# A change to a kernel

A Trainium2 kernel in raw Bass. Each change is traced through the code before it is run; then its result is given, and at the end why.

## The inputs

From the reference program:

~~~python
D_MODEL = 1024
BATCH = 1
SEQ = 512
DEPTH = 1
GDN_HEADS = 8
GDN_DK = 128
GDN_DV = 128
GDN_CONV = 4
CHUNK = 64
SC_WIDTH = D_MODEL
SC_CONV = 3
D_FF_RAW = (8 * D_MODEL + 2) // 3
D_FF = (D_FF_RAW + 255) // 256 * 256
EPS = 1e-6
N_MOD = 6
QK_W = GDN_HEADS * GDN_DK
V_W = GDN_HEADS * GDN_DV
QKV_W = 2 * QK_W + V_W
Q_OFF = 0
K_OFF = Q_OFF + QK_W
V_OFF = K_OFF + QK_W
Z_OFF = V_OFF + V_W
A_OFF = Z_OFF + V_W
BETA_OFF = A_OFF + GDN_HEADS
SCB_OFF = BETA_OFF + GDN_HEADS
SCC_OFF = SCB_OFF + SC_WIDTH
SCX_OFF = SCC_OFF + SC_WIDTH
GA_OFF = SCX_OFF + SC_WIDTH
GB_OFF = GA_OFF + D_MODEL
IN_COLS = GB_OFF + D_MODEL
DEPTH_2 = 2
N_MIXERS = 4
NORM_EPS = 1e-6
ROPE_THETA = 10000.0
HEAD_DIM = 64
NEG_INF = -1e30
POOL_WINDOWS = (2, 4, 8, 16)
POOL_GROUP = D_MODEL // len(POOL_WINDOWS)
DIFF_HEADS = D_MODEL // (2 * HEAD_DIM)
DIFF_SUBLN_EPS = 1e-5
Q_BLOCK = 128
LRU_WIDTH = D_MODEL
LRU_BLOCKS = D_MODEL // HEAD_DIM
LRU_BLOCK_DIM = LRU_WIDTH // LRU_BLOCKS
LRU_CONV = 4
def setup_inputs(seed=0):
    out = dict(first_inputs(seed))
    for name, value in second_inputs(seed + 1).items():
        if name != "x":
            out[name + "_2"] = value
    return out
def setup_inputs(seed=0):
    import zlib
    import numpy as np
    out = dict(_drawn_inputs(seed))
    spreads = {}
    factors = {'norm1_w': 6.455,
     'gdn_norm_w': 64.0,
     'norm2_w': 64.0,
     'diff_lam_q1_2': 4.619,
     'diff_lam_k1_2': 3.298,
     'diff_lam_k2_2': 2.911,
     'ffn_conv_b_2': 4.737,
     'gdn_a_log': 3.138}
    for name, (base, spread) in spreads.items():
        noise = np.random.default_rng([zlib.crc32(name.encode()), seed]).standard_normal(out[name].shape)
        drawn = base * np.exp(spread * noise) if base else spread * noise
        out[name] = jnp.asarray(drawn.astype(out[name].dtype))
    for name, factor in factors.items():
        out[name] = (out[name] * factor).astype(out[name].dtype)
    return out
~~~

## The kernel

This version passes the check below. Parts that the changes do not touch are left out, as marked.

~~~python
from contextlib import ExitStack
import numpy as np
import concourse.bass as bass
from concourse import mybir
F32, F32R, I32 = mybir.dt.float32, mybir.dt.float32r, mybir.dt.int32
ALU = mybir.AluOpType
ACT = mybir.ActivationFunctionType
AX_X = mybir.AxisListType.X
MULT, ADD, SUB = ALU.mult, ALU.add, ALU.subtract
P = 128
T = 512
D = 1024
KD = D // P
NC = T // P
H = 8
FF = 2816
KF = FF // P
UPS = KF // 2
RING = 4
WINDOWS = (2, 4, 8, 16)
EDGE = WINDOWS[-1] // 2
LEVELS = 6
EPS = 1e-6
SUBLN_EPS = 1e-5
LAM_INIT = 0.8 - 0.6 * float(np.exp(-0.3))
Q0, K0, V0, Z0 = 0, D, 2 * D, 3 * D
AB0 = 4 * D
SCB0 = AB0 + 2 * H
SCC0, SCX0 = SCB0 + D, SCB0 + 2 * D
GA0, GB0 = SCB0 + 3 * D, SCB0 + 4 * D
SH1, SC1, G1, SH2, SC2, G2, SHF, SCF = range(0, 64, 8)
V_BADA, V_BADAF, V_N1, V_N2, V_NF, V_C, V_MIX, V_PSC, V_FIN = 0, 48, 64, 72, 80, 88, 96, 112, 120
V_CONV, V_SCONV, V_GNW, V_SUB = 128, 224, 248, 249
V_FCW = (256, 384)
# ... lines 35 to 41 stand in the diff
S_HALF, S_GNW, S_PI2, S_SUB, S_LAM = 0, 1, 2, 3, 4
S_DT = 5
S_MS, S_RSTD, S_KSQ, S_KSS, S_KN = 8, 12, 16, 20, 24
S_EG, S_ELAST, S_ELEFT, S_LEFT, S_OMS, S_ON = 28, 32, 36, 40, 44, 48
S_KB, S_KBEG, S_KDEC, S_G = 52, 56, 60, 64
S_MAX, S_NEG, S_SUM, S_REC, S_L = 16, 20, 24, 28, 32
def constants():
    s, c = np.arange(P)[:, None], np.arange(P)[None, :]
    tile = np.zeros((P, C_COL + 8), np.float32)
# ... lines 51 to 53 left out
    tile[:, C_LOW:C_LOW + P] = np.where(c >= s, 0.0, FORBIDDEN)
    tile[:, C_L1:C_L1 + P] = (s % 2 == 0) & (c == s + 1)
    inv = (np.float32(10000.0) ** (-np.arange(0, 64, 2, dtype=np.float32) / np.float32(64))).astype(np.float32)
# ... lines 57 to 62 stand in the diff
        masks[:, n, :] = (s // (2 * b) == c // (2 * b)) & (s % (2 * b) < b) & (c % (2 * b) >= b)
    t = np.arange(T)
    edges = [w / (np.minimum(t + w // 2, T) - np.maximum(t - w // 2, 0)) for w in WINDOWS]
# ... lines 66 to 68 left out
    def __init__(self, n0, step=0, i=0):
        self.n0, self.step, self.i = n0, step, i
        self.slot, self.raw = n0 % RING, n0 % 2
        self.before = n0 + step * i
        self.loads = n0 // 2 + (step // 2) * i
    def ahead(self):
        return Tile(self.n0 + RING, self.step, self.i)
class Stage:
    def __init__(self, tile0, tiles, base, banks, times):
        self.tile0, self.tiles, self.base, self.banks, self.times = tile0, tiles, base, banks, times
    def tile(self, t, i):
        return Tile(self.tile0 + t, self.tiles, i) if self.times > 1 else Tile(self.tile0 + t)
    def out(self, j, i):
        b = self.banks[j]
        loop = self.banks.count(b) * i if self.times > 1 else 0
        return b, self.base[b] + self.banks[:j].count(b) + loop
    def after_first(self):
        base = [n + self.banks.count(b) for b, n in enumerate(self.base)]
# ... lines 87 to 90 left out
    def stage(self, tiles, banks, times=1):
# ... lines 92 to 97 left out
DVE_STEPS = ["g_col", "kss", "decay_arg", "g_left", "kb", "kb_decay", "lower", "u_pairs", "u0", "q_g", "qk"]
# ... lines 99 to 134 left out
def step(steps, name, h):
    return len(steps) * h + (2 + steps.index(name))
def heads(steps, h):
    return len(steps) * h + 1
def block_kernel(nc, a, out):
    stream = Stream()
    AB = stream.stage(1, [0])
    QKVZ = stream.stage(4, [1, 0, 1, 0])
    HEAD = stream.stage(8, [0, 1] * 4, H - 1)
    LAST = stream.stage(4, [0, 1] * 2)
    GATE_B = stream.stage(4, [0, 1] * 2, 2)
    GATE = stream.stage(8, [0, 1] * 4, 2)
    WO = stream.stage(4, [0, 1, 5, 6], 2)
    UP = [stream.stage(4, [0, 1, 5, 6], UPS)]
    DOWN = [stream.stage(12, [0, 1] * 2, 2)]
    POOLW = stream.stage(2, [0, 1] * 4)
    UP.append(stream.stage(4, [0, 1, 5, 6], UPS))
    DOWN.append(stream.stage(12, [0, 1] * 2, 2))
    ATT_Q = stream.stage(3, [0, 1, 0])
# ... lines 154 to 156 left out
    ATT_WO = stream.stage(1, [0, 1] * 4)
# ... lines 158 to 160 left out
    N_MIX, N_FFN, N_OUT1, N_POOL, N_FFN0, N_ATT, N_FFN1, N_OUT2 = range(8)
    SPLIT_NORMS = (N_MIX, N_FFN, N_FFN0, N_ATT, N_FFN1)
    POOL_SUMS = (N_MIX, N_FFN, N_OUT1, N_ATT, N_OUT2)
    DVE_SUMS = (N_POOL, N_FFN0, N_FFN1)
    SCALED_NORMS = (N_MIX, N_FFN, N_OUT1, N_FFN0, N_ATT, N_FFN1, N_OUT2)
    def split_base(r):
        return KD * SPLIT_NORMS.index(r)
    def scaled_base(r):
        return KD * SCALED_NORMS.index(r)
# ... lines 170 to 174 left out
    with ctx:
# ... lines 176 to 187 left out
        h_hi = sb("h_hi", [P, KD, T], F32R)
        h_lo = sb("h_lo", [P, KD, T], F32R)
        cst = sb("cst", [P, C_COL + 8])
        masks = sb("masks", [P, LEVELS, P])
        vec = sb("vec", [P, 4 * P])
        mod = sb("mod", [P, 64])
        wsc = sb("wsc", [P, 3, KD])
# ... lines 195 to 203 left out
        sq_sum = sb("sq_sum", [P, T])
        sq_tmp = sb("sq_tmp", [P, T])
        tmp = sb("tmp", [P, 6, T])
        wide = place[0]
# ... lines 208 to 213 stand in the diff
        ada0_sum = sb("ada0_sum", [P, 2 * D], at=wide + 18432 + 65536)
        ab_f = sb("ab_f", [P, T], at=wide)
        ab = [sb(f"ab{n}", [P, NC, 2 * H], at=wide + 2048 + 256 * n) for n in range(7)]
# ... lines 217 to 225 left out
        ada_w = sb("ada_w", [P, 2, KD // 2, P], at=work + 2048 * len(names))
# ... lines 227 to 255 left out
        def bank(b):
            return ps[:, b, :]
        def chunks(v):
            return v.rearrange("p (n c) -> p n c", n=NC)
        def part(v, n):
            return v[:, P * n:P * n + P]
# ... lines 262 to 265 left out
        def col4(c):
            return small[:, c:c + NC]
        def dyn(buf, m):
            if isinstance(m, int):
                return buf[:, m]
            return buf[:, bass.ds(m, 1), :].rearrange("p o t -> p (o t)")
        def col(buf, c):
            return buf[:, c:c + 1] if isinstance(c, int) else buf[:, bass.ds(c, 1)]
        def head_cols(tok, c):
            if isinstance(c, int):
                return tok[:, :, c]
            return tok[:, :, bass.ds(c, 1)].rearrange("p n o -> p (n o)")
        def sem(name):
            return ctx.enter_context(nc.semaphore(name))
        w_landed = [sem("w_landed0"), sem("w_landed1")]
        hi_ready, lo_ready = sem("hi_ready"), sem("lo_ready")
        tile_done = sem("tile_done")
        out_used = {b: sem(f"out_used{b}") for b in (0, 1, 5, 6)}
        cst_in, pack_in, x_in, ab_in = sem("cst_in"), sem("pack_in"), sem("x_in"), sem("ab_in")
        ada_in = [sem(f"ada_in{n}") for n in range(4)]
        edges_in, pos_in, lam_in_s, out_done = sem("edges_in"), sem("pos_in"), sem("lam_in_s"), sem("out_done")
        pro_pe, pro_act, pro_dve, pro_pool = sem("pro_pe"), sem("pro_act"), sem("pro_dve"), sem("pro_pool")
        x_even, x_odd = sem("x_even"), sem("x_odd")
        ada0_own, ab_act, ab_dve, ab_pe = sem("ada0_own"), sem("ab_act"), sem("ab_dve"), sem("ab_pe")
# ... lines 290 to 296 stand in the diff
        ada_land = [sem("ada_land0"), sem("ada_land1")]
        ada_own = sem("ada_own")
        sc_split, mixed, mix_hi, mix_lo = sem("sc_split"), sem("mixed"), sem("mix_hi"), sem("mix_lo")
        f_act, f_dve, f_hi, f_lo = sem("f_act"), sem("f_dve"), sem("f_hi"), sem("f_lo")
        pl_dve, pl_pool, pl_hi, pl_lo = sem("pl_dve"), sem("pl_pool"), sem("pl_hi"), sem("pl_lo")
        t_pe, t_dve, t_act, t_pool = sem("t_pe"), sem("t_dve"), sem("t_act"), sem("t_pool")
        rp_pe, rp_act, rp_dve, wo_add = sem("rp_pe"), sem("rp_act"), sem("rp_dve"), sem("wo_add")
        fin_pe, fin_act = sem("fin_pe"), sem("fin_act")
        wo_out, pl_out = sem("wo_out"), sem("pl_out")
        def rows(w):
            return w.rearrange("(k p) c -> p k c", p=P)
        w_in, w_ada, w_ada_f = rows(a["w_in"][0]), rows(a["w_ada"][0]), rows(a["w_ada_f"])
# ... lines 309 to 317 left out
        def double(engine, bufs, n):
            src, dst = bufs[0] if n == 0 else bufs[1 + (n - 1) % 2], bufs[1 + n % 2]
            back, ahead, cut = (1, 0, 1) if n == 0 else (1 << (n - 1), 1 << (n - 1), 1 << n)
            lo, hi = cut, T + 2 * EDGE - cut
# ... lines 322 to 324 left out
        def _(sp):
# ... lines 326 to 367 left out
            for t in range(2):
                tile = POOLW.tile(t, 0)
                sp.wait_ge(lo_ready, tile.before - 1)
                dst = raw[:, tile.raw].rearrange("p (g k e) c -> p (g k) (e c)", g=2, k=2)
# ... lines 372 to 380 left out
            def wo_rows(stage, i, h):
                tile = stage.tile(0, i)
                sp.wait_ge(lo_ready, tile.before - 1)
                sp.dma_start(raw[:, tile.raw], w_ao[bass.ds(h * P, P), :].rearrange("p (m c) -> p m c", c=P))\
                  .then_inc(w_landed[tile.raw], 16)
            for t, which in enumerate((1, 0, 2)):
                load(ATT_0.tile(t, 0), cols(w_qkv, P + which * D))
            with sp.Fori(0, H - 2) as i:
                wo_rows(ATT_H, i, i)
                for t, which in enumerate((1, 0, 2)):
                    load(ATT_H.tile(1 + t, i), cols(w_qkv, i * P + (which * D + 2 * P)))
# ... lines 392 to 397 left out
            sp.wait_ge(out_done, 16 * KD)
        @block.gpsimd
# ... lines 400 to 455 stand in the diff
                    add(w, w, cact[:, 1, 4 * half:4 * half + 4].unsqueeze(2).to_broadcast([P, 4, P]), MULT)
                    add(w[:, 0:2], w[:, 0:2], w[:, 2:4])
                    add(w[:, 0] if half else ada_s[:, j], w[:, 0], w[:, 1])
# ... lines 459 to 465 stand in the diff
                    if n >= 2:
                        pool.wait_ge(g_pe, step(PE_STEPS, f"y{n - 2}", h))
# ... lines 468 to 475 stand in the diff
                nc.gpsimd.tensor_tensor(col4(S_ON), col4(S_OMS), minus_half, ALU.pow).then_inc(g_pool, 1)
# ... lines 477 to 499 stand in the diff
                nc.gpsimd.tensor_tensor(col4(S_ON), col4(S_OMS), minus_half, ALU.pow).then_inc(t_pool, 1)
            def add_projection(stage, i, h):
# ... lines 502 to 507 left out
            with pool.Fori(0, H - 2) as i:
                add_projection(ATT_H, i, i)
                att_head(i + 1)
# ... lines 511 to 517 stand in the diff
            def split(tile):
                if isinstance(tile.before, int) and tile.before >= N_TILES:
                    return
                act.wait_ge(w_landed[tile.raw], 16 * tile.loads + 16)
                if tile.n0 >= RING:
                    act.wait_ge(tile_done, tile.before - 3)
                nc.scalar.activation(w_hi[:, tile.slot], raw[:, tile.raw], ACT.Copy).then_inc(hi_ready, 1)
            def next_tile(stage, t, i):
                tile = stage.tile(t, i)
                split(tile.ahead())
                act.wait_ge(tile_done, tile.before + 1)
                return stage.out(t, i)
            def normed(r, scale, shift):
# ... lines 531 to 557 stand in the diff
            act.dma_start(cst[:], a["const_tile"]).then_inc(cst_in, 16)
            act.dma_start(masks[:], a["const_masks"]).then_inc(cst_in, 16)
# ... lines 560 to 563 left out
            for first, src in ((V_BADA, by_tile(a["b_ada"][0])), (V_BADAF, by_tile(a["b_ada_f"])),
# ... lines 565 to 572 left out
                act.dma_start(pack[first % P:first % P + src.shape[0], first // P, :], src).then_inc(pack_in, 16)
# ... lines 574 to 576 left out
            for m in range(1, KD, 2):
                act.wait_ge(pro_pe, m + 1)
                nc.scalar.activation(x[:, m], bank(m), ACT.Copy).then_inc(x_odd, 1)
            act.wait_ge(pro_dve, 3)
            nc.scalar.activation(cact[:, 0], vec[:, V_C:V_C + KD], ACT.Tanh, scale=0.5).then_inc(pro_act, 1)
# ... lines 582 to 588 stand in the diff
            act.wait_ge(ab_dve, 1)
            nc.scalar.activation(ab[1][:], ab[0][:], ACT.Abs).then_inc(ab_act, 1)
            act.wait_ge(ab_act, 1)
            nc.scalar.activation(ab[1][:], ab[1][:], ACT.Exp, scale=-1.0).then_inc(ab_act, 1)
            act.wait_ge(ab_in, 32)
            nc.scalar.activation(alog[:], alog[:], ACT.Exp).then_inc(ab_act, 1)
            def conv_tap(stage, t, i, n, hh):
                b, before = stage.out(t, i)
                act.wait_ge(tile_done, stage.tile(t, i).before + 1)
                nc.scalar.activation(conv_bufs[n][:], bank(b), ACT.Copy, scale=col(vec, hh + (V_CONV + 72 + 8 * n)))\
                  .then_inc(cv_act, 1)
            def conv_tanh(stage, t, i, n, hh):
                b, before = stage.out(t, i)
                act.wait_ge(out_used[b], before + 1)
                if not (isinstance(hh, int) and hh == 0 and n == 0):
                    act.wait_ge(cv_dve, 10 * hh + 3 * n)
                nc.scalar.activation(gd["th"][:], conv_bufs[n][:], ACT.Tanh, scale=0.5).then_inc(cv_act, 1)
            def z_tile(stage, t, i, hh):
                b, before = stage.out(t, i)
                act.wait_ge(tile_done, stage.tile(t, i).before + 1)
                nc.scalar.activation(gd["z_g"][:], bank(b), ACT.Copy, scale=small[:, S_GNW:S_GNW + 1]).then_inc(cv_act, 1)
                act.wait_ge(cv_dve, 10 * hh + 9)
                nc.scalar.activation(gd["th"][:], bank(b), ACT.Tanh, scale=0.5).then_inc(out_used[b], 1)
# ... lines 612 to 614 left out
            for n in range(3):
                split(QKVZ.tile(n, 0).ahead())
                conv_tap(QKVZ, n, 0, n, 0)
                conv_tanh(QKVZ, n, 0, n, 0)
            split(QKVZ.tile(3, 0).ahead())
            z_tile(QKVZ, 3, 0, 0)
            def head(stage, i, h):
                more = stage is HEAD
                def ahead(t):
                    split(stage.tile(t, i).ahead())
# ... lines 625 to 673 left out
                nc.scalar.activation(gd["dec"][:], bank(3), ACT.Square).then_inc(g_act, 1)
                if more:
# ... lines 676 to 678 left out
                    nc.scalar.activation(dyn(ga_t, h), bank(b), ACT.Tanh, scale=0.5).then_inc(out_used[b], 1)
                after_dve("o_scale")
                nc.scalar.activation(dyn(og_hi, h), gd["low_d"][:], ACT.Copy).then_inc(g_act, 1)
# ... lines 682 to 686 left out
                else:
                    b, before = next_tile(stage, 3, i)
                    nc.scalar.activation(dyn(ga_t, h), bank(b), ACT.Tanh, scale=0.5).then_inc(out_used[b], 1)
            with act.Fori(0, H - 1) as h:
                head(HEAD, h, h)
            head(LAST, 0, H - 1)
            act.wait_ge(out_used[LAST.out(2, 0)[0]], LAST.out(2, 0)[1] + 1)
            act.wait_ge(g_dve, heads(DVE_STEPS, H))
            nc.scalar.activation(sc_hi[:], sc_out[:], ACT.Copy).then_inc(sc_split, 1)
            act.wait_ge(sc_split, 2)
            with act.Fori(0, 2) as i:
                for t in range(4):
                    b, before = next_tile(GATE_B, t, i)
                    nc.scalar.activation(dyn(gb_t, 4 * i + t), bank(b), ACT.Tanh, scale=0.5).then_inc(out_used[b], 1)
            with act.Fori(0, 2) as i:
                for m in range(4):
                    split(GATE.tile(2 * m, i).ahead())
# ... lines 704 to 712 stand in the diff
                nc.scalar.activation(tmp[:, 1], tmp[:, 0], ACT.Abs).then_inc(rp_act, 1)
                act.wait_ge(rp_act, 2)
                nc.scalar.activation(at["cos"][:], tmp[:, 1], ACT.Sin, bias=small[:, S_PI2:S_PI2 + 1], scale=-1.0)\
                  .then_inc(rp_act, 1)
            def feed_forward(f):
                base = 0 if f == 0 else 2 * UPS + 4 * UPS * (f - 1)
                with act.Fori(0, UPS) as i:
                    for j in range(2):
                        b, before = next_tile(UP[f], 2 * j, i)
                        if f == 0:
                            nc.scalar.activation(tmp[:, j], bank(b), ACT.Tanh, scale=0.5).then_inc(f_act, 1)
                        else:
                            nc.scalar.activation(tmp[:, 2 + j], bank(b), ACT.Identity,
                                                 bias=col(vec, 2 * i + (V_FCB + KF * (f - 1) + j)),
                                                 scale=col(vec, 2 * i + (V_FCW[f - 1] + KF + j))).then_inc(f_act, 1)
                            act.wait_ge(out_used[b], before + 1)
                            nc.scalar.activation(tmp[:, j], tmp[:, 2 + j], ACT.Gelu).then_inc(f_act, 1)
                        split(UP[f].tile(2 * j + 1, i).ahead())
                        b, before = UP[f].out(2 * j + 1, i)
                        act.wait_ge(out_used[b], before + 1)
# ... lines 733 to 747 stand in the diff
                act.wait_ge(pl_dve, POOL_STEP[m // 2])
                nc.scalar.activation(p_hi[:, m], pool_d[:, m], ACT.Copy, scale=col(vec, V_MIX + m)).then_inc(pl_hi, 1)
            for m in range(KD):
                b, before = POOLW.out(m, 0)
                act.wait_ge(out_used[b], before + 1)
                square(N_FFN0, m)
            for t in range(2):
                split(POOLW.tile(t, 0).ahead())
            normed_hi(N_FFN0)
# ... lines 757 to 760 left out
            def rope_tile(stage, t, j, i, n, name):
                tile = stage.tile(t, i)
                split(tile.ahead())
# ... lines 764 to 771 left out
                nc.scalar.activation(at[name][:], at["rot"][:], ACT.Copy).then_inc(rp_act, 1)
# ... lines 773 to 788 left out
            def att_head(stage, i, h, wo, nxt):
                t0, j0 = (1, KD) if wo else (0, 0)
                for q in range(NC):
# ... lines 792 to 796 left out
                    for c in range(2):
                        s = 2 * (q % 2) + c
                        e = nc.scalar.activation(prob[:, q % 2, c], bank(2 + s), ACT.Exp, bias=small[:, S_NEG + s:S_NEG + s + 1],
                                                 scale=0.125, accum_out=small[:, S_SUM + s:S_SUM + s + 1])
# ... lines 801 to 828 left out
            for m in range(KD):
                b, before = ATT_WO.out(m, 0)
                act.wait_ge(out_used[b], before + 1)
                square(N_FFN1, m)
            split(ATT_WO.tile(0, 0).ahead())
            normed_hi(N_FFN1)
# ... lines 835 to 838 left out
        def _(dve):
            def split(tile):
                if isinstance(tile.before, int) and tile.before >= N_TILES:
                    return
                dve.wait_ge(hi_ready, tile.before + 1)
                nc.vector.tensor_tensor(w_lo[:, tile.slot], raw[:, tile.raw], w_hi[:, tile.slot].bitcast(F32), SUB)\
                  .then_inc(lo_ready, 1)
            def next_tile(stage, t, i):
                tile = stage.tile(t, i)
                split(tile.ahead())
# ... lines 849 to 884 stand in the diff
                    dve.wait_ge(n_hi, split_base(r) + m + 1)
                    nc.vector.tensor_tensor(h_lo[:, m], tmp[:, 2 + m % 4], h_hi[:, m].bitcast(F32), SUB).then_inc(h_ready, 1)
                for m in range(KD):
                    if m >= 4:
                        if r == N_OUT2:
                            dve.wait_ge(fin_pe, m - 3)
                        else:
                            dve.wait_ge(h_ready, split_base(r) + m - 3)
                    nc.vector.scalar_tensor_tensor(tmp[:, 2 + m % 4], x[:, m], vec[:, gain + m:gain + m + 1], bank(3), MULT, MULT)\
                      .then_inc(n_ht, 1)
                    if r in SPLIT_NORMS and m:
                        lo(m - 1)
                if r in SPLIT_NORMS:
                    lo(KD - 1)
            nc.vector.memset(raw[:], 0.0).then_inc(pro_dve, 1)
            nc.vector.memset(small[:], 0.0).then_inc(pro_dve, 1)
            for m in range(0, KD, 2):
                dve.wait_ge(pro_pe, m + 1)
                nc.vector.tensor_copy(x[:, m], bank(m)).then_inc(x_even, 1)
# ... lines 904 to 917 left out
            for turn, n in enumerate((0, 2, 3)):
                dve.wait_ge(ada_in[n], 16)
                total = ada0_sum[:, T * n:T * n + T]
                for k in range(KD):
                    src = ada0[:, k, T * n:T * n + T]
                    if k == 0:
                        nc.vector.tensor_scalar(total, src, cact[:, 1, k:k + 1], None, MULT).then_inc(ada0_own, 1)
                    else:
                        dve.wait_ge(ada0_own, KD * turn + k)
                        nc.vector.scalar_tensor_tensor(total, src, cact[:, 1, k:k + 1], total, MULT, ADD).then_inc(ada0_own, 1)
                if turn == 1:
                    mean_squares(N_MIX)
            split(Tile(0))
            split(Tile(1))
            dve.wait_ge(pro_pe, 10)
            nc.vector.tensor_tensor(mod[:, 0:16], bank(1)[:, 0:16], vec[:, V_BADA:V_BADA + 16], ADD).then_inc(pro_dve, 1)
# ... lines 934 to 940 stand in the diff
            b, before = next_tile(AB, 0, 0)
            nc.vector.tensor_scalar(ab_f[0:2 * H], bank(b)[0:2 * H], small[0:2 * H, S_DT:S_DT + 1], None, ADD)\
# ... lines 943 to 997 left out
            for n in range(3):
                split(QKVZ.tile(n, 0).ahead())
                conv_taps(QKVZ, n, 0, n, 0)
                conv_silu(n, 0)
            split(QKVZ.tile(3, 0).ahead())
            z_silu(QKVZ, 3, 0, 0)
            def head(stage, i, h):
                more = stage is HEAD
                scx, scb = (4, 5) if more else (1, 2)
                def ahead(t):
                    split(stage.tile(t, i).ahead())
# ... lines 1009 to 1032 left out
                def own(name):
# ... lines 1034 to 1062 left out
                for n in range(NC):
                    qk = nc.vector.scalar_tensor_tensor(part(gd["qk_t"], n), part(bank(6), n), small[:, S_KN + n:S_KN + n + 1],
# ... lines 1065 to 1162 left out
            with dve.Fori(0, 2) as i:
                for t in range(4):
                    split(GATE_B.tile(t, i).ahead())
# ... lines 1166 to 1181 left out
            with dve.Fori(0, 2) as i:
                for t in range(4):
                    b, before = WO.out(t, i)
                    tile = WO.tile(t, i)
                    xm = dyn(x, 4 * i + t)
# ... lines 1187 to 1205 left out
            def feed_forward(f):
                base = 0 if f == 0 else 2 * UPS + 4 * UPS * (f - 1)
                own = 2 * UPS * (f - 1)
                with dve.Fori(0, UPS) as i:
                    for j in range(2):
# ... lines 1211 to 1227 left out
                        else:
                            dve.wait_ge(f_act, 4 * i + (base + 2 * j + 2))
                            nc.vector.tensor_tensor(gu, tmp[:, j], bank(bu), MULT).then_inc(out_used[bu], 1)
# ... lines 1231 to 1233 left out
                def down(i):
                    for m in range(4):
                        for c in range(2):
                            split(DOWN[f].tile(3 * m + c, i).ahead())
                        last = DOWN[f].tile(3 * m + 2, i)
                        dve.wait_ge(tile_done, last.before + 1)
                        b, before = DOWN[f].out(m, i)
                        xm = dyn(x, 4 * i + m)
                        if f == 0:
                            nc.vector.scalar_tensor_tensor(xm, bank(b), col(mod, 4 * i + (G2 + m)), xm, MULT, ADD)\
                              .then_inc(out_used[b], 1)
                        else:
                            nc.vector.tensor_tensor(xm, xm, bank(b), ADD).then_inc(out_used[b], 1)
                        split(last.ahead())
# ... lines 1248 to 1250 left out
                    down(0)
                    down(1)
# ... lines 1253 to 1259 stand in the diff
            nc.vector.tensor_copy(pos_f[32:33], pos_i[0:1]).then_inc(rp_dve, 1)
            nc.vector.memset(win[0][:], 0.0).then_inc(pl_dve, 1)
            token_factor(N_POOL)
# ... lines 1263 to 1265 left out
            inside = slice(EDGE, EDGE + T)
# ... lines 1267 to 1270 left out
            def less_centre(bufs, group, count):
# ... lines 1272 to 1276 left out
                nc.vector.scalar_tensor_tensor(pool_d[:, 2 * group:2 * group + 2], total[:, :, inside], 1.0 / width,
                                               bufs[0][:, :, inside], MULT, SUB).then_inc(pl_dve, 1)
                assert count + 2 == POOL_STEP[group]
            def pool_lo(group):
                for m in (2 * group, 2 * group + 1):
                    dve.wait_ge(pl_hi, m + 1)
                    nc.vector.scalar_tensor_tensor(p_lo[:, m], pool_d[:, m], vec[:, V_MIX + m:V_MIX + m + 1],
                                                   p_hi[:, m].bitcast(F32), MULT, SUB).then_inc(pl_lo, 1)
# ... lines 1285 to 1296 left out
            dve.wait_ge(n_ht, scaled_base(N_OUT1) + KD)
# ... lines 1298 to 1318 left out
            mixed_in(1)
            pool_lo(last_group)
# ... lines 1321 to 1327 stand in the diff
            feed_forward(1)
            normed_gain(N_ATT, V_MIX + KD)
# ... lines 1330 to 1335 left out
            nc.vector.scalar_tensor_tensor(small[0:1, S_SUM:S_SUM + 1], small[0:1, S_NEG:S_NEG + 1], LAM_INIT,
                                           small[0:1, S_NEG + 1:S_NEG + 2], ADD, SUB).then_inc(rp_dve, 1)
            def rope_tile(stage, t, j, i, n, name):
                split(stage.tile(t, i).ahead())
# ... lines 1340 to 1351 left out
            split(ATT_Q.tile(2, 0).ahead())
            dve.wait_ge(rp_pe, 2)
            nc.vector.tensor_copy(small[:, S_LAM:S_LAM + 1], bank(7)[:, 0:1]).then_inc(t_dve, 1)
            def att_head(stage, i, h, wo, nxt):
                t0, j0 = (1, KD) if wo else (0, 0)
                def own(name):
# ... lines 1358 to 1394 left out
                if wo:
                    split(stage.tile(0, i).ahead())
# ... lines 1397 to 1399 left out
                nc.vector.tensor_scalar(col4(S_OMS), bank(7)[:, 0:NC], SUBLN_EPS, None, ADD).then_inc(t_dve, 1)
# ... lines 1401 to 1405 left out
                nc.vector.tensor_tensor(at["ao_lo"][:], at["o_n"][:], at["ao_hi"][:].bitcast(F32), SUB).then_inc(t_dve, 1)
                if nxt:
                    split(stage.tile(t0 + 2, i).ahead())
            att_head(ATT_0, 0, 0, False, True)
            with dve.Fori(0, H - 2) as i:
# ... lines 1411 to 1413 left out
            for m in range(KD):
# ... lines 1415 to 1418 left out
                    dve.wait_ge(tile_done, ATT_WO.tile(0, 0).before + 1)
                nc.vector.tensor_tensor(x[:, m], x[:, m], bank(b), ADD).then_inc(out_used[b], 1)
# ... lines 1421 to 1427 stand in the diff
            normed_gain(N_OUT2, V_FIN)
        @block.tensor
        def _(pe):
            def open_out(out):
                b, before = out
                if not (isinstance(before, int) and before == 0):
                    pe.wait_ge(out_used[b], before)
                return b
            def term(dst, tile, k, hi, lo, first, last):
                nc.tensor.matmul(dst, w_hi[:, tile.slot, k], hi, start=first, stop=False)
                nc.tensor.matmul(dst, w_hi[:, tile.slot, k], lo, start=False, stop=False)
                return nc.tensor.matmul(dst, w_lo[:, tile.slot, k], hi, start=False, stop=last)
            def quarter(stage, t, j, i, q):
# ... lines 1441 to 1444 left out
                for k in (2 * q, 2 * q + 1):
                    last = term(bank(stage.banks[j]), tile, k, h_hi[:, k], h_lo[:, k], k == 0, k == KD - 1)
                if q == 3:
                    last.then_inc(tile_done, 1)
            def eighth(stage, t, i, k):
# ... lines 1450 to 1453 left out
                last = term(bank(stage.banks[t]), tile, k, h_hi[:, k], h_lo[:, k], k == 0, k == KD - 1)
                if k == KD - 1:
                    last.then_inc(tile_done, 1)
            def product(stage, t, i, hi, lo):
# ... lines 1458 to 1460 left out
                for k in range(KD):
                    last = term(bank(b), tile, k, hi[:, k], lo[:, k], k == 0, k == KD - 1)
                last.then_inc(tile_done, 1)
            def turn(dst, src, n_rows=P):
                return nc.tensor.transpose(dst, src, ident[0:n_rows, 0:n_rows])
            def product_group(outs, hi, lo, ready, together=KD):
# ... lines 1467 to 1471 left out
                for k in range(together):
                    pe.wait_ge(ready[0], ready[1] + k + 1)
                    for tile, b in pairs:
                        last = term(bank(b), tile, k, hi[:, k], lo[:, k], k == 0, k == KD - 1)
                        if k == KD - 1:
                            last.then_inc(tile_done, 1)
                for n, (tile, b) in enumerate(pairs):
                    for k in range(together, KD):
                        if n == 0:
                            pe.wait_ge(ready[0], ready[1] + k + 1)
                        last = term(bank(b), tile, k, hi[:, k], lo[:, k], False, k == KD - 1)
                    if together < KD:
                        last.then_inc(tile_done, 1)
            def rows_of(b, c):
                for n in range(NC):
                    t = turn(part(bank(b), n), small[:, c + n:c + n + 1].to_broadcast([P, P]))
# ... lines 1488 to 1498 stand in the diff
                    sums(r)
                pe.wait_ge(n_pool, r + 1)
                rows_of(3, S_RSTD).then_inc(n_pe, 1)
            pe.wait_ge(x_in, 16)
            pe.wait_ge(cst_in, 32)
            for m in range(KD):
                for n in range(NC):
                    t = turn(part(bank(m), n), x_tok[:, n, P * m:P * m + P])
                t.then_inc(pro_pe, 1)
            pe.wait_ge(pack_in, 16 * 17)
            pe.wait_ge(x_even, 1)
# ... lines 1510 to 1512 left out
            pe.wait_ge(x_odd, 1)
# ... lines 1514 to 1540 left out
            def head(stage, i, h, fills):
# ... lines 1542 to 1637 left out
            def feed_forward(f, r):
# ... lines 1639 to 1644 left out
                with pe.Fori(0, 2) as i:
                    for m in range(4):
                        b = open_out(DOWN[f].out(m, i))
                        for c in range(3):
# ... lines 1649 to 1651 left out
                            for k in range(min(KD, KF - KD * c)):
                                n = KD * c + k
                                last = term(bank(b), tile, k, act_hi[:, n], act_lo[:, n], n == 0, n == KF - 1)
# ... lines 1655 to 1661 left out
            for t in range(2):
                tile = POOLW.tile(t, 0)
                pe.wait_ge(lo_ready, tile.before + 1)
                for j in range(4):
                    group, half = divmod(4 * t + j, 2)
                    b = open_out(POOLW.out(4 * t + j, 0))
                    pe.wait_ge(pl_lo, 2 * group + 2)
                    for k in range(2):
                        n = 2 * group + k
                        last = term(bank(b), tile, 4 * (group % 2) + 2 * k + half, p_hi[:, n], p_lo[:, n], k == 0, k == 1)
# ... lines 1672 to 1680 left out
            def projection(stage, i, h, ms):
# ... lines 1682 to 1685 left out
                for m in ms:
                    b = open_out(stage.out(m, i))
                    last = term(bank(b), tile, m, at["ao_hi"][:], at["ao_lo"][:], True, True)
# ... lines 1689 to 1769 left out
~~~

## The check

Each version is built for the chip and then run in the instruction-level simulator with its race detector on. The run must end, and the outputs must be finite and agree with the reference within bounds. A version can fail by a data race, a semaphore race, a deadlock, NaN or inf, wrong values, a read of memory that it has not written, or a refusal by the build. The simulator fills memory that was never written with NaN and refuses most reads of bytes that still belong to an earlier tile.

## Change 1, to the kernel above

~~~diff
--- before.py
+++ after.py
@@ -35,7 +35,7 @@
 V_FCB, V_FFN = 322, 366
 PACK_ROWS = (128, 122, 126, 66)
 C_ID, C_ONE, C_LOW, C_L1, C_UP, C_COL = 0, P, 2 * P, 3 * P, 4 * P, 5 * P
-C_FREQ, C_SIGN, C_MEAN, C_ZERO = C_COL, C_COL + 1, C_COL + 2, C_COL + 4
+C_FREQ, C_SIGN, C_MEAN, C_INVD, C_ZERO = C_COL, C_COL + 1, C_COL + 2, C_COL + 3, C_COL + 4
 TWO_PI = (6.28125, 0.0019350051879882812, 3.0199157663e-07)
 FORBIDDEN = -1e4
 MAGIC = 12582912.0
@@ -57,6 +57,7 @@
     tile[:, C_FREQ] = np.tile(inv, 4)
     tile[:, C_SIGN] = np.where(np.arange(P) % 64 < 32, -1.0, 1.0)
     tile[:, C_MEAN] = 1.0 / P
+    tile[:, C_INVD] = 1.0 / D
     masks = np.zeros((P, LEVELS, P), np.float32)
     for n in range(LEVELS):
         b = 2 << n
@@ -208,6 +209,7 @@
         end = nc.sbuf_usable_end // 64 * 64
         ident, ones = cst[:, C_ID:C_ID + P], cst[:, C_ONE:C_ONE + P]
         one_col = cst[:, C_ONE:C_ONE + 1]
+        inv_d_col = cst[:, C_INVD:C_INVD + 1]
         x_tok = sb("x_tok", [P, NC, D], at=wide)
         pack = sb("pack", [P, 4, P], at=wide + 16384)
         ada0 = sb("ada0", [P, KD, 2 * D], at=wide + 18432)
@@ -290,7 +292,7 @@
         mod_ready = sem("mod_ready")
         sq_own, sq_done = sem("sq_own"), sem("sq_done")
         fsq_act, fsq_add = sem("fsq_act"), sem("fsq_add")
-        n_pe, n_dve, n_pool = sem("n_pe"), sem("n_dve"), sem("n_pool")
+        n_pe, n_dve, n_pool, sq_last = sem("n_pe"), sem("n_dve"), sem("n_pool"), sem("sq_last")
         n_t, n_ht, n_hi, h_ready = sem("n_t"), sem("n_ht"), sem("n_hi"), sem("h_ready")
         g_pe, g_dve, g_act, g_pool = sem("g_pe"), sem("g_dve"), sem("g_act"), sem("g_pool")
         cv_act, cv_dve, sc_dve = sem("cv_act"), sem("cv_dve"), sem("sc_dve")
@@ -400,56 +402,42 @@
         def _(pool):
             minus_half = small[:, S_HALF:S_HALF + 1].to_broadcast([P, NC])
             done = {"own": 0, "sum": 0}
-            def clear_sum():
-                nc.gpsimd.memset(sq_sum[:], 0.0).then_inc(sq_own, 1)
-                done["own"] += 1
-                pool.wait_ge(sq_own, done["own"])
-            def add_square(xm, own, summed):
-                if not (isinstance(summed, int) and summed == 0):
-                    pool.wait_ge(sq_done, summed)
-                nc.gpsimd.tensor_tensor(sq_tmp[:], xm, xm, MULT).then_inc(sq_own, 1)
-                pool.wait_ge(sq_own, own + 1)
-                nc.gpsimd.tensor_tensor(sq_sum[:], sq_sum[:], sq_tmp[:], ADD).then_inc(sq_done, 1)
-            def sum_in_loop(stage):
-                clear_sum()
-                with pool.Fori(0, 2) as i:
-                    for m in range(4):
-                        b, before = stage.out(m, i)
-                        pool.wait_ge(out_used[b], before + 1)
-                        add_square(dyn(x, 4 * i + m), 4 * i + (done["own"] + m), 4 * i + (done["sum"] + m))
-                done["own"] += KD
-                done["sum"] += KD
-            def sum_flat(ready):
-                clear_sum()
-                for m in range(KD):
-                    ready(m)
-                    add_square(x[:, m], done["own"], done["sum"])
+            def add_square(m):
+                if m == 0:
+                    nc.gpsimd.tensor_tensor(sq_sum[:], x[:, m], x[:, m], MULT).then_inc(sq_done, 1)
+                else:
+                    pool.wait_ge(sq_done, done["sum"])
+                    nc.gpsimd.tensor_tensor(sq_tmp[:], x[:, m], x[:, m], MULT).then_inc(sq_own, 1)
                     done["own"] += 1
-                    done["sum"] += 1
+                    pool.wait_ge(sq_own, done["own"])
+                    nc.gpsimd.tensor_tensor(sq_sum[:], sq_sum[:], sq_tmp[:], ADD).then_inc(sq_done, 1)
+                done["sum"] += 1
             def factor(r):
                 pool.wait_ge(n_dve, r + 1)
                 nc.gpsimd.tensor_tensor(col4(S_RSTD), col4(S_MS), minus_half, ALU.pow).then_inc(n_pool, 1)
+            def sum_seven(stage):
+                for m in range(KD - 1):
+                    b, before = stage.out(m % 4, m // 4)
+                    pool.wait_ge(out_used[b], before + 1)
+                    add_square(m)
             pool.wait_ge(pro_dve, 2)
             nc.gpsimd.memset(small[:, S_HALF:S_HALF + 1], -0.5).then_inc(pro_pool, 1)
             pool.wait_ge(pro_pool, 1)
-            sum_flat(lambda m: pool.wait_ge(x_odd if m % 2 else x_even, m // 2 + 1))
+            for m in range(KD):
+                pool.wait_ge(x_odd if m % 2 else x_even, m // 2 + 1)
+                add_square(m)
             factor(N_MIX)
-            def head(h):
+            def ada_load(h, j, half):
+                ks = slice(4 * half, 4 * half + 4)
+                src = w_ada[:, ks, bass.ds(h * (4 * P) + (2 * D + j * P), P)] if j < 4 else \
+                    w_ada_f[:, ks, bass.ds(h * (2 * P) + (j - 4) * P, P)]
+                nc.gpsimd.dma_start(ada_w[:, half], src).then_inc(ada_land[half], 16)
+            def head(h, more):
                 own = [42 * h + 1]
-                def ada_load(j, half):
-                    ks = slice(4 * half, 4 * half + 4)
-                    src = w_ada[:, ks, bass.ds(h * (4 * P) + (2 * D + j * P), P)] if j < 4 else \
-                        w_ada_f[:, ks, bass.ds(h * (2 * P) + (j - 4) * P, P)]
-                    nc.gpsimd.dma_start(ada_w[:, half], src).then_inc(ada_land[half], 16)
                 def add(dst, a, b, op=ADD):
                     nc.gpsimd.tensor_tensor(dst, a, b, op).then_inc(ada_own, 1)
                     own[0] += 1
                     pool.wait_ge(ada_own, own[0])
-                pool.wait_ge(ada_own, own[0])
-                ada_load(0, 0)
-                ada_load(0, 1)
-                pool.wait_ge(g_dve, step(DVE_STEPS, "kss", h))
-                nc.gpsimd.tensor_tensor(col4(S_KN), col4(S_KSS), minus_half, ALU.pow).then_inc(g_pool, 1)
                 def modulation(j, half):
                     w = ada_w[:, half]
                     pool.wait_ge(ada_land[half], 96 * h + 16 * (j + 1))
@@ -459,7 +447,13 @@
                     if half:
                         add(ada_s[:, j], ada_s[:, j], w[:, 0])
                     if j < 5:
-                        ada_load(j + 1, half)
+                        ada_load(h, j + 1, half)
+                    elif more:
+                        ada_load(h + 1, 0, half)
+                modulation(0, 0)
+                pool.wait_ge(g_dve, step(DVE_STEPS, "kss", h))
+                nc.gpsimd.tensor_tensor(col4(S_KN), col4(S_KSS), minus_half, ALU.pow).then_inc(g_pool, 1)
+                modulation(0, 1)
                 pool.wait_ge(g_pe, heads(PE_STEPS, h))
                 pool.wait_ge(g_dve, step(DVE_STEPS, "lower", h))
                 for n in range(LEVELS):
@@ -468,8 +462,8 @@
                     nc.gpsimd.tensor_tensor(chunks(low_part[n % 2][:]), chunks(gd["low"][:]), every(masks[:, n]), MULT)\
                       .then_inc(g_pool, 1)
                     if n >= 1:
-                        modulation((n - 1) // 2, (n - 1) % 2)
-                for n in range(LEVELS - 1, 12):
+                        modulation((n + 1) // 2, (n + 1) % 2)
+                for n in range(LEVELS + 1, 12):
                     modulation(n // 2, n % 2)
                 pool.sem_inc(g_pool, 1)
                 pool.wait_ge(g_dve, step(DVE_STEPS, "o_mean", h))
@@ -477,23 +471,25 @@
             pool.wait_ge(ab_dve, AB_LINKS)
             pool.sem_inc(g_pool, 1)
             pool.sem_inc(ada_own, 1)
+            for half in range(2):
+                ada_load(0, 0, half)
             with pool.Fori(0, H - 1) as h:
-                head(h)
-            head(H - 1)
+                head(h, True)
+            head(H - 1, False)
             pool.wait_ge(mixed, KD)
             pool.wait_ge(mix_lo, KD)
-            sum_in_loop(WO)
+            sum_seven(WO)
             factor(N_FFN)
-            sum_in_loop(DOWN[0])
+            sum_seven(DOWN[0])
             factor(N_OUT1)
+            factor(N_POOL)
             nc.gpsimd.memset(win_l[0][:], 0.0).then_inc(pl_pool, 1)
-            factor(N_POOL)
             pool.wait_ge(pl_dve, POOL_NORMED)
             for n in range(len(WINDOWS)):
                 pool.wait_ge(pl_pool, n + 1)
                 double(nc.gpsimd, win_l, n).then_inc(pl_pool, 1)
             factor(N_FFN0)
-            sum_in_loop(DOWN[1])
+            sum_seven(DOWN[1])
             factor(N_ATT)
             def att_head(h):
                 pool.wait_ge(t_dve, step(ATT_DVE, "mean", h))
@@ -511,7 +507,7 @@
             add_projection(ATT_7, 0, H - 2)
             att_head(H - 1)
             factor(N_FFN1)
-            sum_in_loop(DOWN[2])
+            sum_seven(DOWN[2])
             factor(N_OUT2)
         @block.scalar
         def _(act):
@@ -531,27 +527,28 @@
                 base = scaled_base(r)
                 for m in range(KD):
                     act.wait_ge(n_t, base + m + 1)
-                    dst = x[:, m] if r == N_OUT1 else tmp[:, 2 + m % 2]
-                    if m >= 2 and r in SPLIT_NORMS:
-                        act.wait_ge(h_ready, split_base(r) + m - 1)
-                    nc.scalar.activation(dst, tmp[:, m % 2], ACT.Identity, bias=shift(m), scale=scale(m)).then_inc(n_ht, 1)
-                    if r in SPLIT_NORMS:
-                        act.wait_ge(n_ht, base + m + 1)
-                        nc.scalar.activation(h_hi[:, m], dst, ACT.Copy).then_inc(n_hi, 1)
-                    if r == N_OUT1 and m:
+                    nc.scalar.activation(x[:, m], tmp[:, m % 2], ACT.Identity, bias=shift(m), scale=scale(m)).then_inc(n_ht, 1)
+                    if m:
                         act.wait_ge(n_ht, base + m)
                         square(N_POOL, m - 1)
-                if r == N_OUT1:
-                    act.wait_ge(n_ht, base + KD)
-                    square(N_POOL, KD - 1)
+                act.wait_ge(n_ht, base + KD)
+                square(N_POOL, KD - 1)
+            def shifted_hi(r, shift):
+                for m in range(KD):
+                    act.wait_ge(n_ht, scaled_base(r) + m + 1)
+                    nc.scalar.activation(h_hi[:, m], tmp[:, 2 + m % 4], ACT.Identity, bias=shift(m)).then_inc(n_hi, 1)
             def normed_hi(r):
                 for m in range(KD):
                     act.wait_ge(n_ht, scaled_base(r) + m + 1)
                     nc.scalar.activation(h_hi[:, m], tmp[:, 2 + m % 4], ACT.Copy).then_inc(n_hi, 1)
             def square(r, m):
                 if m >= 4:
-                    act.wait_ge(fsq_add, (KD - 1) * DVE_SUMS.index(r) + max(1, m - 4))
+                    act.wait_ge(fsq_add, (KD - 2) * DVE_SUMS.index(r) + max(1, m - 4))
                 nc.scalar.activation(tmp[:, 2 + m % 4], x[:, m], ACT.Square).then_inc(fsq_act, 1)
+            def square_last(stage):
+                b, before = stage.out(3, 1)
+                act.wait_ge(out_used[b], before + 1)
+                nc.scalar.activation(tmp[:, 5], x[:, KD - 1], ACT.Square).then_inc(sq_last, 1)
             def output(m):
                 act.wait_ge(fin_pe, m + 1)
                 nc.scalar.activation(o_tok[:, :, P * m:P * m + P], chunks(bank(4 + m % 2)), ACT.Copy).then_inc(fin_act, 1)
@@ -582,7 +579,7 @@
             split(Tile(0))
             split(Tile(1))
             act.wait_ge(mod_ready, 1)
-            normed(N_MIX, lambda m: col(wsc[:, 0], m), lambda m: col(mod, SH1 + m))
+            shifted_hi(N_MIX, lambda m: col(mod, SH1 + m))
             split(Tile(2))
             split(Tile(3))
             split(AB.tile(0, 0).ahead())
@@ -704,9 +701,10 @@
                     split(GATE.tile(2 * m + 1, i).ahead())
                     act.wait_ge(mixed, 4 * i + (m + 1))
                     nc.scalar.activation(dyn(h_hi, 4 * i + m), dyn(ga_t, 4 * i + m), ACT.Copy).then_inc(mix_hi, 1)
-            with act.Fori(0, 2) as i:
-                for t in range(4):
-                    split(WO.tile(t, i).ahead())
+            for n in range(KD):
+                if n == KD - 1:
+                    square_last(WO)
+                split(WO.tile(n % 4, n // 4).ahead())
             def rope_tables():
                 act.wait_ge(rp_dve, 8)
                 nc.scalar.activation(at["sin"][:], tmp[:, 0], ACT.Sin).then_inc(rp_act, 1)
@@ -733,15 +731,12 @@
                         nc.scalar.activation(dyn(act_hi, 2 * i + j), tmp[:, 4 + j], ACT.Copy).then_inc(f_hi, 1)
                 if f == 1:
                     rope_tables()
-                if f == 2:
-                    for n in range(24):
-                        split(DOWN[f].tile(n % 12, n // 12).ahead())
-                else:
-                    with act.Fori(0, 2) as i:
-                        for t in range(12):
-                            split(DOWN[f].tile(t, i).ahead())
+                for n in range(24):
+                    if n == 23:
+                        square_last(DOWN[f])
+                    split(DOWN[f].tile(n % 12, n // 12).ahead())
             act.wait_ge(mod_ready, 2)
-            normed(N_FFN, lambda m: col(wsc[:, 1], m), lambda m: col(mod, SH2 + m))
+            shifted_hi(N_FFN, lambda m: col(mod, SH2 + m))
             feed_forward(0)
             normed(N_OUT1, lambda m: col(wsc[:, 2], m), lambda m: col(mod, SHF + m))
             for m in range(KD):
@@ -849,36 +844,40 @@
                 dve.wait_ge(tile_done, tile.before + 1)
                 return stage.out(t, i)
             def add_square(r, m):
-                base = (KD - 1) * DVE_SUMS.index(r)
+                base = (KD - 2) * DVE_SUMS.index(r)
                 dve.wait_ge(fsq_act, KD * DVE_SUMS.index(r) + m + 1)
                 if m > 1:
                     dve.wait_ge(fsq_add, base + m - 1)
                 nc.vector.tensor_tensor(sq_sum[:], tmp[:, 2] if m == 1 else sq_sum[:], tmp[:, 2 + m % 4], ADD).then_inc(fsq_add, 1)
             def mean_squares(r):
                 dve.wait_ge(n_pe, 2 * r + 1)
-                nc.vector.tensor_scalar(col4(S_MS), bank(2)[:, 0:NC], 1.0 / D, EPS, MULT, ADD).then_inc(n_dve, 1)
+                nc.vector.tensor_scalar(col4(S_MS), bank(2)[:, 0:NC], EPS, None, ADD).then_inc(n_dve, 1)
             def token_factor(r):
                 if r != N_MIX:
                     mean_squares(r)
                 dve.wait_ge(n_pe, 2 * r + 2)
-            def lo_part(r, m):
-                dve.wait_ge(n_hi, split_base(r) + m + 1)
-                nc.vector.tensor_tensor(h_lo[:, m], tmp[:, 2 + m % 2], h_hi[:, m].bitcast(F32), SUB).then_inc(h_ready, 1)
             def normed(r):
                 token_factor(r)
                 for m in range(KD):
                     if m >= 2:
                         dve.wait_ge(n_ht, scaled_base(r) + m - 1)
                     nc.vector.tensor_tensor(tmp[:, m % 2], x[:, m], bank(3), MULT).then_inc(n_t, 1)
-                    if r in SPLIT_NORMS and m:
-                        lo_part(r, m - 1)
-                    if r == N_OUT1 and m >= 3:
+                    if m >= 3:
                         add_square(N_POOL, m - 2)
-                if r == N_OUT1:
-                    add_square(N_POOL, KD - 2)
-                    add_square(N_POOL, KD - 1)
-                if r in SPLIT_NORMS:
-                    lo_part(r, KD - 1)
+                add_square(N_POOL, KD - 2)
+            def normed_shift(r, scale, shift):
+                token_factor(r)
+                def lo(m):
+                    dve.wait_ge(n_hi, split_base(r) + m + 1)
+                    nc.vector.scalar_tensor_tensor(h_lo[:, m], tmp[:, 2 + m % 4], shift(m), h_hi[:, m].bitcast(F32), ADD, SUB)\
+                      .then_inc(h_ready, 1)
+                for m in range(KD):
+                    if m >= 4:
+                        dve.wait_ge(h_ready, split_base(r) + m - 3)
+                    nc.vector.scalar_tensor_tensor(tmp[:, 2 + m % 4], x[:, m], scale(m), bank(3), MULT, MULT).then_inc(n_ht, 1)
+                    if m:
+                        lo(m - 1)
+                lo(KD - 1)
             def normed_gain(r, gain):
                 token_factor(r)
                 def lo(m):
@@ -934,7 +933,8 @@
             dve.wait_ge(pro_dve, 6)
             nc.vector.scalar_tensor_tensor(wsc[:, 0], mod[:, SC1:SC1 + KD], 1.0, vec[:, V_N1:V_N1 + KD], ADD, MULT)\
               .then_inc(mod_ready, 1)
-            normed(N_MIX)
+            dve.wait_ge(mod_ready, 1)
+            normed_shift(N_MIX, lambda m: col(wsc[:, 0], m), lambda m: col(mod, SH1 + m))
             split(Tile(2))
             split(Tile(3))
             dve.wait_ge(ab_in, 32)
@@ -1253,7 +1253,7 @@
                 else:
                     with dve.Fori(0, 2) as i:
                         down(i)
-            normed(N_FFN)
+            normed_shift(N_FFN, lambda m: col(wsc[:, 1], m), lambda m: col(mod, SH2 + m))
             feed_forward(0)
             normed(N_OUT1)
             dve.wait_ge(pos_in, 16)
@@ -1321,7 +1321,6 @@
             mixed_in(2)
             mixed_in(3)
             add_square(N_FFN0, KD - 2)
-            add_square(N_FFN0, KD - 1)
             for t in range(2):
                 split(POOLW.tile(t, 0).ahead())
             normed_gain(N_FFN0, V_FFN)
@@ -1421,7 +1420,6 @@
                 if m >= 3:
                     add_square(N_FFN1, m - 2)
             add_square(N_FFN1, KD - 2)
-            add_square(N_FFN1, KD - 1)
             split(ATT_WO.tile(0, 0).ahead())
             normed_gain(N_FFN1, V_FFN + KD)
             feed_forward(2)
@@ -1488,11 +1486,19 @@
                 return t
             def sums(r):
                 if r in POOL_SUMS:
-                    pe.wait_ge(sq_done, KD * (POOL_SUMS.index(r) + 1))
+                    pe.wait_ge(sq_done, KD + (KD - 1) * POOL_SUMS.index(r))
                 else:
-                    pe.wait_ge(fsq_add, (KD - 1) * (DVE_SUMS.index(r) + 1))
+                    pe.wait_ge(fsq_add, (KD - 2) * (DVE_SUMS.index(r) + 1))
+                last = r == N_MIX
                 for n in range(NC):
-                    s = nc.tensor.matmul(bank(2)[:, n:n + 1], part(sq_sum, n), one_col, start=True, stop=True)
+                    s = nc.tensor.matmul(bank(2)[:, n:n + 1], part(sq_sum, n), inv_d_col, start=n == 0, stop=last, skip_group_check=True)
+                if not last:
+                    if r in POOL_SUMS:
+                        pe.wait_ge(sq_last, POOL_SUMS.index(r))
+                    else:
+                        pe.wait_ge(fsq_act, KD * (DVE_SUMS.index(r) + 1))
+                    for n in range(NC):
+                        s = nc.tensor.matmul(bank(2)[:, n:n + 1], part(tmp[:, 5], n), inv_d_col, start=False, stop=True, skip_group_check=True)
                 s.then_inc(n_pe, 1)
             def norm(r):
                 if r != N_MIX:
~~~

### Trace

1. Hunks in order.
   - Constants: `C_INVD = C_COL + 3`, filled with `1.0 / D`, and view `inv_d_col`.
   - Semaphores: `sq_last` is new.
   - GpSimd: `add_square` writes `sq_sum` directly at m = 0. `sum_seven` replaces the looped sums. `ada_load` moves out of `head`, the first loads go before the loop, and modulation slots shift. `factor(N_POOL)` moves above the memset of `win_l[0]`.
   - ScalarE: `normed` keeps only the N_OUT1 path. `shifted_hi` serves N_MIX and N_FFN. `square` counts KD - 2 adds. `square_last` writes `tmp[:, 5]`. The split loops of WO and DOWN are unrolled.
   - VectorE: `add_square` and `mean_squares` change, `normed` loses its split path, and `normed_shift` is new. The last `add_square` calls are removed.
   - TensorE: `sums` accumulates two groups into bank 2, columns 0 to 3.

2. Constant column. `cst` is `[P, C_COL + 8]`, so column C_COL + 3 exists, and C_ZERO stays at + 4. The same DMA that carries the other constants writes it, and TensorE waits `pe.wait_ge(cst_in, 32)` before its first work. The scale 1/D moves from `mean_squares` to the matmul, so the mean is applied once.

3. Bank 2 accumulation. The first matmul has `start=n == 0`, which clears the bits of the bank over the written quadrants. Columns 1 to 3 then find clear bits and overwrite. The second four have `start=False` and find bits set, so they add. The Trainium skill's PSUM page gives this as the legal idiom: the first flag only on the first matmul in the bank, disjoint columns after. N_MIX has only the first four, over all eight squares. This closes.

4. GpSimd counts. N_MIX gives sq_done 8. Each later sum gives 7, and the wait `KD + (KD - 1) * POOL_SUMS.index(r)` is 8, 15, 22, 29, 36. For own squares, m = 0 adds nothing to `sq_own`, m = 1 waits sq_done at the running sum, and so on; the counts stay consistent. Overwriting `sq_sum` at m = 0 of WO comes long after TensorE's N_MIX read, since `factor(N_MIX)` waited on `n_dve`, which follows `n_pe`.

5. Does `square_last` clobber `tmp[:, 5]`? For DOWN, the previous readers are ScalarE's `act_hi` copy and VectorE's remainder, both needed by the DOWN matmuls before `out_used` of (3, 1) can rise. After it, the next writer in N_FFN is `normed_shift` at m = 3, behind `n_pe >= 2r + 2`. `sq_last` reaches 1, 2, 3, 4 for WO and the three DOWNs, matching indices 1 to 4.

6. VectorE sums. Adds run for m = 1 to 6, six per sum. `square(r, 7)` waits base + 3, the add that consumed square 3 in `tmp[:, 5]`. Square 7 itself goes to TensorE through `fsq_act >= KD * (index + 1)`. These counts agree.

7. Modulation loads. Halves cost 3 and 4 adds, times six is 42, matching `42 * h + 1`. `ada_land` rises 96 per half per head, and each load into `ada_w[:, half]` follows a wait on the add that last read it. The slots are (0,0), (0,1), then n = 1 to 5 give (1,0) to (3,0), then 7 to 11; all twelve occur once. One question remains: `modulation(0, 0)` of head h + 1 now writes `ada_s[:, 0]` before `pool.wait_ge(g_pe, heads(PE_STEPS, h))`. Whether TensorE's read of the previous head's `ada_s` is already ordered by the `o_mean` wait depends on left-out TensorE and VectorE lines, so it stays undecided.

8. `normed_shift`, N_MIX. VectorE writes `tmp[:, 2 + m % 4]` and increments `n_ht`. ScalarE's `shifted_hi` waits `scaled_base(r) + m + 1`, that is 1 to 8, then 9 to 16 for N_FFN. `lo(m)` waits `n_hi`, and reuse at m = 4 waits `h_ready` base + 1. The remainder (t + shift) - h_hi keeps the same value as before. Two chained operations with one PSUM tensor, `bank(3)`, are legal. No cycle here.

9. What else did the old VectorE `normed` signal? It ended each tile with `.then_inc(n_t, 1)`, and was called for N_MIX, N_FFN and N_OUT1. Those gave `n_t` 8, 16 and 24. After the change the first two calls are `normed_shift`, which increments `n_ht` and `h_ready` but never `n_t`. `normed_gain` also never increments `n_t`.

10. The reader. ScalarE's `normed` keeps `base = scaled_base(r)` and `act.wait_ge(n_t, base + m + 1)`. SCALED_NORMS still begins `(N_MIX, N_FFN, N_OUT1, ...)`, so N_OUT1 has index 2 and base 16. At m = 0 ScalarE waits `n_t >= 17`.

11. Run N_OUT1. `n_t` enters at 0. VectorE at m = 0 and m = 1 raises it to 2. At m = 2 it waits `n_ht >= scaled_base(N_OUT1) + 1 = 17`. `n_ht` stands at 16 after N_MIX and N_FFN, and its next increment is the activation behind ScalarE's `n_t >= 17`. Even all eight VectorE tiles would only bring `n_t` to 8. Could a left-out line raise `n_t`? In the passing version 8 + 8 matched base 16 exactly, so an extra increment there would have released ScalarE before VectorE wrote `tmp`. The count resolves to no other source before this point.

12. Weighing. ScalarE holds at 17 and VectorE at m = 2; neither can move, on every schedule. The `ada_s` ordering of step 7 lies earlier but rests on unseen lines and is only possible. The forecast is a hang at the N_OUT1 norm.

Verdict before the run: it deadlocks (chance of passing: 3 in 100).

### Result

The version deadlocked.

~~~text
DeadlockException: Deadlock detected!
simulate(): machine quiescent with 56 timeline(s) still parked — deadlock:
  core 0 I-1472: parked on SemWait { wait: SyncWait { sync_type: semaphore, id: 137, ant_name: Some("n_dve"), wait_mode: sem_ge_imm, wait_value: Some(4), wait_reg: None }, receive_overhead_ns: 35 }
  core 0 I-2410: parked on SemWait { wait: SyncWait { sync_type: semaphore, id: 140, ant_name: Some("n_t"), wait_mode: sem_ge_imm, wait_value: Some(17), wait_reg: None }, receive_overhead_ns: 8 }
[cut]
~~~

## Trying a fix

Steps 9 to 11 found it: the parked `n_t` wait for 17 is ScalarE's at m = 0 of N_OUT1, with base 16. The `n_dve` wait for 4 is `factor(N_POOL)`, stuck downstream. ScalarE must count `n_t` from zero; the `n_ht` base stays. The message is cut.

~~~diff
--- before.py
+++ after.py
@@ -527,5 +527,5 @@
                 base = scaled_base(r)
                 for m in range(KD):
-                    act.wait_ge(n_t, base + m + 1)
+                    act.wait_ge(n_t, m + 1)
                     nc.scalar.activation(x[:, m], tmp[:, m % 2], ACT.Identity, bias=shift(m), scale=scale(m)).then_inc(n_ht, 1)
                     if m:
~~~

Only N_OUT1 still raises `n_t`, so waits of 1 to 8 match VectorE's eight products, while `n_ht` still runs from 17 to 24. The six adds and eight squares of N_POOL interleave without a cycle. The remaining risk is code that the hang kept from running: `square_last` on later stages, reuse of `tmp[:, 5]`, or a left-out line. The printed counts agree there, so a pass is likely. Chance of passing: 86 in 100.

The patched version passed the check.

The run confirms that counting `n_t` from zero ends the deadlock and that no second fault lay behind it in the check; the patched version was not run on a chip. The patch cures the fault: each activation still waits for its own tile's product. It adds no order and gives up no part of change 1. The printed lines show no other `n_t` wait to mend.

## Why change 1 failed

The rule comes from the code: a wait at a running total passes only if that many increments reach the semaphore. Before the change the shared base was right for both semaphores, because the two earlier norms raised `n_t` and `n_ht` alike; afterwards, of the two, they raise only `n_ht`. A chip would hang too, because the missing increments are absent from the program.

The trace in hindsight. The forecast of a hang was right, and steps 9 to 11 decided it.

The "same value" in step 8 holds only up to rounding: the scale is now multiplied in before `bank(3)`.

Step 5 leans on left-out feed-forward lines for VectorE's read of `tmp[:, 5]`; ScalarE's `act_hi` copy is printed in the diff. Step 7 left open whether TensorE's read of `ada_s` is ordered before `modulation(0, 0)` of the next head. The patched version keeps that order of lines and passed the race detector, which settles the doubt for the simulator. Step 11 excluded unseen increments by arguing from the old counts, and the runs agree.

To carry over. When some callers of a shared routine move to one that no longer increments a semaphore, recount every remaining wait on that semaphore, above all one whose threshold uses a base over all callers. Here `n_t` lost 16 increments while `scaled_base` still counted them.
